# A change to a kernel

A Trainium2 kernel in raw Bass. Each change is traced through the code before it is run; then its result is given, and at the end why.

## The inputs

From the reference program:

~~~python
D_MODEL = 1024
BATCH = 1
SEQ = 256
DEPTH = 2
HEAD_DIM = 64
MOBA_HEADS = 8
SWA_HEADS = 8
SWA_KV_HEADS = 2
MOBA_WIDTH = MOBA_HEADS * HEAD_DIM
SWA_WIDTH = SWA_HEADS * HEAD_DIM
SWA_KV_WIDTH = SWA_KV_HEADS * HEAD_DIM
MIX_WIDTH = MOBA_WIDTH + SWA_WIDTH
IN_WIDTH = 3 * MOBA_WIDTH + SWA_WIDTH + 2 * SWA_KV_WIDTH
MOBA_BLOCK = 256
MOBA_TOPK = 3
MOBA_Q_CHUNK = 32
SWA_WINDOW = 128
D_FF = -(-8 * D_MODEL // (3 * 256)) * 256
ROPE_THETA = 10000.0
EPS = 1e-6
NEG_INF = -1e30
SPLIT_OFFSETS = [MOBA_WIDTH, 2 * MOBA_WIDTH, 3 * MOBA_WIDTH,
                 3 * MOBA_WIDTH + SWA_WIDTH, 3 * MOBA_WIDTH + SWA_WIDTH + SWA_KV_WIDTH]
kernel_name = "hymba_moba_swa_sink_sandwich_trunk"
_drawn_inputs = setup_inputs
def setup_inputs(seed: int = 0) -> dict:
    key = jax.random.key(seed)
    ks = jax.random.split(key, 16)
    f32 = jnp.float32
    def nrm(k, shape, scale):
        return jax.random.normal(k, shape, f32) * scale
    def gain(k, width):
        return 1.0 + 0.05 * jax.random.normal(k, (DEPTH, width), f32)
    return {
        "x": jax.random.normal(ks[0], (BATCH, SEQ, D_MODEL), f32),
        "w_in": nrm(ks[1], (DEPTH, D_MODEL, IN_WIDTH), D_MODEL ** -0.5),
        "b_in": nrm(ks[2], (DEPTH, IN_WIDTH), 0.02),
        "w_out": nrm(ks[3], (DEPTH, MIX_WIDTH, D_MODEL), MIX_WIDTH ** -0.5),
        "g_attn_pre": gain(ks[4], D_MODEL),
        "g_attn_post": gain(ks[5], D_MODEL),
        "g_moba_out": gain(ks[6], MOBA_WIDTH),
        "g_swa_out": gain(ks[7], SWA_WIDTH),
        "attn_sinks": nrm(ks[8], (DEPTH, SWA_HEADS), 0.5),
        "g_ffn_pre": gain(ks[9], D_MODEL),
        "g_ffn_post": gain(ks[10], D_MODEL),
        "w_gate": nrm(ks[11], (DEPTH, D_MODEL, D_FF), D_MODEL ** -0.5),
        "w_up": nrm(ks[12], (DEPTH, D_MODEL, D_FF), D_MODEL ** -0.5),
        "w_down": nrm(ks[13], (DEPTH, D_FF, D_MODEL), D_FF ** -0.5),
    }
def setup_inputs(seed=0):
    import zlib
    import numpy as np
    out = dict(_drawn_inputs(seed))
    spreads = {}
    factors = {'attn_sinks': 3.348}
    for name, (base, spread) in spreads.items():
        noise = np.random.default_rng([zlib.crc32(name.encode()), seed]).standard_normal(out[name].shape)
        drawn = base * np.exp(spread * noise) if base else spread * noise
        out[name] = __import__('jax').numpy.asarray(drawn.astype(out[name].dtype))
    for name, factor in factors.items():
        out[name] = (out[name] * factor).astype(out[name].dtype)
    return out
~~~

## The kernel

This version passes the check below. Parts that the changes do not touch are left out, as marked.

~~~python
from contextlib import ExitStack
import concourse.bass as bass
from concourse import mybir
F32 = mybir.dt.float32
F32R = mybir.dt.float32r
BF16 = mybir.dt.bfloat16
ACT = mybir.ActivationFunctionType
ALU = mybir.AluOpType
AX = mybir.AxisListType
P = 128
D = 1024
T = 2
SEQ = P * T
HEAD = 64
HEADS = 8
GROUP = HEADS * HEAD
KV = 2 * HEAD
IN = 4 * GROUP + 2 * KV
FF = 2816
BANK = 512
SCALE = HEAD ** -0.5
EPS = 1e-6
NEG = -1e30
MOBA, SWA = 0, 1
BLOCK = 2048
BLOCKS = [("in", 0, 8, 3 * GROUP + GROUP, 256)]
for col in (3 * GROUP, GROUP, 0, 2 * GROUP):
    BLOCKS += [("in", k, 4, col, BANK) for k in (0, 4)]
FIRST_OUT = len(BLOCKS)
BLOCKS += [("out", k, 4, col, BANK) for k in (4, 0) for col in (0, BANK)]
FIRST_FFN = len(BLOCKS)
FFN_CHUNKS = -(-FF // BANK)
# ... lines 33 to 35 left out
FIRST_DOWN = len(BLOCKS)
KF = FF // P
KF_OWN = 20
BLOCKS += [("down", k, 2, 0, D) for k in range(0, KF, 2)]
NB = len(BLOCKS)
PROJ_COLS = [(4 * GROUP, 256), (3 * GROUP, BANK), (GROUP, BANK), (0, BANK), (2 * GROUP, BANK)]
RAW = 3
SLOTS = 4
SKIP_AT = 38
def slot(b, slots=SLOTS):
    return b % slots if b < SKIP_AT else (b - NB) % slots
def before(b, slots=SLOTS):
    c = b - 1
    while slot(c % NB, slots) != slot(b, slots):
        c -= 1
    return c
def freed_by(b):
    needs = [max(before(x) for x in range(c + 1)) for c in range(NB)]
    return [c for c in range(NB) if needs[c] == b]
def completes(b, t):
    m, k0, nk, col, n = BLOCKS[b]
    if m == "down":
        return [("down", t, c) for c in range(2)] if k0 + nk == KF else []
    if m == "out":
        return [("out", t, col // BANK)] if k0 == 0 else []
    if k0 + nk < D // P:
        return []
    return [("proj", (b + 1) // 2, t)] if m == "in" else [(m, col // BANK, t)]
ROUNDS = [(0, (0, 1, 2, 3)), (1, (0, 1)), (1, (2, 3))]
class Order:
    def __init__(self, names):
        self.names = list(names)
        self.at = {n: i for i, n in enumerate(self.names)}
        self.n = len(self.names)
        self.said = 0
    def tick(self, name):
        assert self.names[self.said % self.n] == name, (self.names[self.said % self.n], name)
        self.said += 1
    def before(self, L, name):
        return L * self.n + self.at[name]
    def done(self, L, name):
        return L * self.n + self.at[name] + 1
HOLDS = [[] for _ in range(8)]
# ... lines 79 to 103 left out
BANK_OF = {name: b for b in range(8) for name in HOLDS[b]}
def trunk(nc, x_in, w_in, b_in, w_out, g_attn_pre, g_attn_post, g_moba, g_swa, sinks_in,
          g_ffn_pre, g_ffn_post, w_gate, w_up, w_down, cos_in, sin_in, out):
    depth = w_in.shape[0]
    weights = {"in": w_in, "out": w_out, "gate": w_gate, "up": w_up, "down": w_down}
    with ExitStack() as ctx:
        def sb(name, shape, dt=F32):
            return ctx.enter_context(nc.sbuf_tensor(name, shape, dt))
        def sem(name):
            return ctx.enter_context(nc.semaphore(name))
# ... lines 114 to 121 left out
        gain_b = sb("gain_b", [P, D])
# ... lines 123 to 130 left out
        silu = [work[:, 6 + t, :] for t in range(T)]
# ... lines 132 to 146 left out
        ss_y, rstd_y = norms[:, 4:8].rearrange("p (t c) -> p t c", t=T), norms[:, 8:10]
# ... lines 148 to 151 left out
        bank = [ctx.enter_context(nc.psum_tensor(f"bank{b}", [P, BANK], F32)) for b in range(8)]
# ... lines 153 to 160 left out
        places_free = sem("places_free")
        out_done = sem("out_done")
        const_ready = sem("const_ready")
        hi_ready = sem("hi_ready")
        lo_ready = sem("lo_ready")
        block_used = sem("block_used")
        full = [sem(f"full{b}") for b in range(8)]
        drained = [sem(f"drained{b}") for b in range(8)]
        hiT_ready = sem("hiT_ready")
        x_ready = sem("x_ready")
        rows_ready = sem("rows_ready")
        squares_x = sem("squares_x")
        rstd_x_ready = sem("rstd_x_ready")
        squares_y = sem("squares_y")
        rstd_y_ready = sem("rstd_y_ready")
        rotated = sem("rotated")
        max_ready = sem("max_ready")
        sink_arg_ready = sem("sink_arg_ready")
        sink_exp_ready = sem("sink_exp_ready")
        probsT_used = sem("probsT_used")
        o_ready = sem("o_ready")
        rstd_o_ready = sem("rstd_o_ready")
        o_scaled = sem("o_scaled")
        eps_added = sem("eps_added")
        pool_step = sem("pool_step")
        dve_step = sem("dve_step")
        HELD = [Order(names) for names in HOLDS]
        RAW_IN = [Order([b for b in range(NB) if slot(b, RAW) == n]) for n in range(RAW)]
        USED = Order([b for b in range(NB) if not completes(b, T - 1)])
        tiles = [(ph, t) for ph in range(2) for t in range(T)]
        X_READY, ROWS, SQ_X, R_X, R_Y = (Order(tiles) for _ in range(5))
        SQ_Y = Order([(ph, t, c) for ph, t in tiles for c in range(2)])
        groups = [(SWA, 0), (SWA, 1), (MOBA, 0), (MOBA, 1)]
        O_READY, R_O, O_SCALED = (Order(groups) for _ in range(3))
        ROTATED = Order([(0, 0), (1, 0), (0, 1), (1, 1), (2, 0), (2, 1), (3, 0), (3, 1)])
        rounds = [(g, r) for g in (SWA, MOBA) for r in range(3)]
        MAX = Order(rounds)
        PV = Order([(g, r, j) for g, r in rounds for j in range(2) if r == 1 or j == 0])
        SINK_ARG, SINK_EXP = Order([0, 1]), Order([0, 1])
        HIT = Order([("ht", 0, 0, 0), ("ht", 0, 0, 1), ("ht", 0, 1, 0), ("ht", 0, 1, 1), ("mix", SWA, 0),
                     ("mix", SWA, 1), ("mix", MOBA, 0), ("mix", MOBA, 1), ("ht", 1, 0, 0), ("ht", 1, 0, 1),
                     ("ht", 1, 1, 0), ("ht", 1, 1, 1)] + [("ft", c, t) for c in range(FFN_CHUNKS) for t in range(T)])
        def transposed(name):
            if name[0] == "ht":
                return actT, 4 * name[3], 4, name[2]
            if name[0] == "mix":
                return actT, 4 * name[1], 4, name[2]
            if 4 * name[1] < KF_OWN:
                return fT, 4 * name[1], 4, name[2]
            return actT, 4 * name[1] - KF_OWN, KF - 4 * name[1], name[2]
        def tokens(t):
            return slice(t * P, (t + 1) * P)
        def broadcast(row, width):
            return row.rearrange("(a n) -> a n", a=1).broadcast_to([P, width])
        block = ctx.enter_context(nc.Block())
        @block.sync
        def _(sp):
            def place_free(sem, count):
                sp.wait_ge(sem, count)
                sp.sem_inc(places_free, 1)
            def load_block(L, b, wait=True):
                m, k, nk, col, n = BLOCKS[b]
                r = slot(b, RAW)
                if wait:
                    place_free(lo_ready, L * NB + before(b, RAW) + 1)
                sp.dma_start(raw[:, r, :].rearrange("p (k n) -> p k n", k=nk),
                             weights[m][L, k * P:(k + nk) * P, col:col + n].rearrange("(k p) n -> p k n", p=P)
                             ).then_inc(raw_in[r], 16)
            def load_bias(L, ci):
                col, n = PROJ_COLS[ci]
                sp.dma_start(bias[:, ci % 2, 0:n], broadcast(b_in[L, col:col + n], n)).then_inc(bias_in[ci % 2], 16)
            def load_sinks(L):
                sp.dma_start(sinks[:].rearrange("p j i -> p (j i)"), broadcast(sinks_in[L], HEADS)
                             ).then_inc(sinks_loaded, 16)
            def projected(L, ci, t):
                name = ("proj", ci, t)
                place_free(drained[BANK_OF[name]], HELD[BANK_OF[name]].done(L, name) + 1)
            sp.dma_start(x[:, 0, :], x_in[0, 0:P, :]).then_inc(x_in_done[0], 16)
            sp.dma_start(gain_a[:], broadcast(g_attn_pre[0], D)).then_inc(gain_a_in, 16)
            load_block(0, 0, wait=False)
            load_block(0, 1, wait=False)
            load_block(0, 2, wait=False)
            load_bias(0, 0)
            sp.dma_start(x[:, 1, :], x_in[0, P:SEQ, :]).then_inc(x_in_done[1], 16)
            load_block(0, 3)
            sp.dma_start(cos[:], cos_in.rearrange("(t p) n -> p t n", p=P)).then_inc(tables_in, 16)
            sp.dma_start(sin[:], sin_in.rearrange("(t p) n -> p t n", p=P)).then_inc(tables_in, 16)
            load_sinks(0)
            load_bias(0, 1)
            for L in range(depth):
                for b in range(RAW + 1, NB):
                    load_block(L, b)
                    if b == 6:
                        place_free(rows_ready, ROWS.done(L, (0, 1)))
                        sp.dma_start(gain_a[:, 0:GROUP], broadcast(g_moba[L], GROUP)).then_inc(gain_a_in, 16)
                        sp.dma_start(gain_a[:, GROUP:D], broadcast(g_swa[L], GROUP)).then_inc(gain_a_in, 16)
                        sp.dma_start(gain_b[:], broadcast(g_attn_post[L], D)).then_inc(gain_b_in, 16)
                    if b == 7:
                        projected(L, 0, 1)
# ... lines 260 to 266 left out
                    if b == 15:
                        projected(L, 4, 1)
                        sp.dma_start(gain_ffn, broadcast(g_ffn_pre[L], D)).then_inc(gain_ffn_in, 16)
                    if b == 24:
                        place_free(x_ready, X_READY.done(L, (0, 1)))
                        sp.dma_start(gain_b[:], broadcast(g_ffn_post[L], D)).then_inc(gain_b_in, 16)
                if L < depth - 1:
                    following = L + 1
                    place_free(rows_ready, ROWS.done(L, (1, 1)))
                    sp.dma_start(gain_a[:], broadcast(g_attn_pre[following], D)).then_inc(gain_a_in, 16)
                    load_bias(following, 0)
                    load_bias(following, 1)
                    load_sinks(following)
                    for b in range(RAW + 1):
                        load_block(following, b)
            for t in range(T):
                sp.wait_ge(x_ready, X_READY.done(depth - 1, (1, t)))
                sp.dma_start(out[0, tokens(t), :], x[:, t, :]).then_inc(out_done, 16)
            sp.wait_ge(out_done, 16 * T)
        @block.gpsimd
        def _(pool):
            for b in range(8):
                pool.sem_inc(drained[b], 1)
            pool.sem_inc(block_used, USED.n)
            nc.gpsimd.memset(ident[:], 0.0).then_inc(const_ready, 1)
            nc.gpsimd.memset(masks[:], 0.0).then_inc(const_ready, 1)
            nc.gpsimd.memset(minus_half, -0.5).then_inc(const_ready, 1)
            nc.gpsimd.memset(eps, EPS).then_inc(const_ready, 1)
            pool.wait_ge(const_ready, 4)
            nc.gpsimd.affine_select(out=ident[:], in_=ident[:], compare_op=ALU.not_equal, fill=1.0, base=0,
                                    pattern=[[-1, P]], channel_multiplier=1).then_inc(const_ready, 1)
            for n in (1, 3):
                nc.gpsimd.affine_select(out=masks[:, n, :], in_=masks[:, n, :], compare_op=ALU.is_ge, fill=NEG,
                                        base=0, pattern=[[-1, P]], channel_multiplier=1).then_inc(const_ready, 1)
            nc.gpsimd.affine_select(out=masks[:, 2, :], in_=masks[:, 2, :], compare_op=ALU.is_gt, fill=NEG,
                                    base=0, pattern=[[1, P]], channel_multiplier=-1).then_inc(const_ready, 1)
            PER_LAYER = 20
            n_step = [0]
            def link(L, ins):
                n_step[0] += 1
                ins.then_inc(pool_step, 1)
                pool.wait_ge(pool_step, n_step[0])
            def rotate(L, ci, t):
                if ci == 0:
                    src = stage[t][:, 0:KV].rearrange("p (j i d) -> p j i d", j=2, i=1)
                    dst = roped[t][:, 0:KV].rearrange("p (i j d) -> p j i d", j=2, i=1)
                else:
                    src = stage[t].rearrange("p (j i d) -> p j i d", j=2, i=4)
                    dst = roped[t].rearrange("p (i j d) -> p j i d", j=2, i=4)
                n = src.shape[2]
                half = HEAD // 2
                c = cos[:, t, :].unsqueeze(1).unsqueeze(1).broadcast_to([P, 2, n, half])
# ... lines 319 to 321 left out
                x1, x2 = src[:, :, :, 0:half], src[:, :, :, half:HEAD]
                pool.wait_ge(drained[BANK_OF["proj", ci, t]],
                             HELD[BANK_OF["proj", ci, t]].done(L, ("proj", ci, t)) + 1)
                if ci:
                    b = BANK_OF["qk", ci - 1, t]
                    pool.wait_ge(full[b], HELD[b].done(L, ("qk", ci - 1, t)))
                if (ci, t) != ROTATED.names[0]:
                    pool.wait_ge(rotated, ROTATED.before(L, (ci, t)))
                nc.gpsimd.tensor_tensor(dst[:, :, :, 0:half], x1, c, ALU.mult)
                nc.gpsimd.tensor_tensor(tmp[0], x2, s, ALU.mult)
                nc.gpsimd.tensor_tensor(dst[:, :, :, half:HEAD], x2, c, ALU.mult)
                link(L, nc.gpsimd.tensor_tensor(tmp[1], x1, s, ALU.mult))
# ... lines 334 to 337 left out
            def rms_x(L, ph, t):
                pool.wait_ge(squares_x, SQ_X.done(L, (ph, t)))
                nc.gpsimd.tensor_tensor(ss_x[:, t:t + 1], ss_x[:, t:t + 1], eps, ALU.add).then_inc(eps_added, 1)
                pool.wait_ge(eps_added, R_X.done(L, (ph, t)))
                nc.gpsimd.tensor_tensor(rstd_x[:, t:t + 1], ss_x[:, t:t + 1], minus_half, ALU.pow
                                        ).then_inc(rstd_x_ready, 1)
                R_X.tick((ph, t))
            def rms_y(L, ph, t):
                pool.wait_ge(squares_y, SQ_Y.done(L, (ph, t, 0)))
                link(L, nc.gpsimd.tensor_tensor(ss_y[:, t, 0:1], ss_y[:, t, 0:1], eps, ALU.add))
                pool.wait_ge(squares_y, SQ_Y.done(L, (ph, t, 1)))
                link(L, nc.gpsimd.tensor_tensor(ss_y[:, t, 0:1], ss_y[:, t, 0:1], ss_y[:, t, 1:2], ALU.add))
                nc.gpsimd.tensor_tensor(rstd_y[:, t:t + 1], ss_y[:, t, 0:1], minus_half, ALU.pow
                                        ).then_inc(rstd_y_ready, 1)
                R_Y.tick((ph, t))
            def rms_o(L, g, t):
                b = BANK_OF["pv", g, t]
                pool.wait_ge(drained[b], HELD[b].done(L, ("pv", g, t)) + 1)
                link(L, nc.gpsimd.tensor_tensor(ss_o[:, t:t + 1], ss_o[:, t:t + 1], eps, ALU.add))
                nc.gpsimd.tensor_tensor(rstd_o[:, t:t + 1], ss_o[:, t:t + 1], minus_half, ALU.pow
                                        ).then_inc(rstd_o_ready, 1)
                R_O.tick((g, t))
# ... lines 360 to 363 left out
            for L in range(depth):
# ... lines 365 to 371 left out
                rotate(L, 3, 0)
                rotate(L, 3, 1)
                rms_o(L, SWA, 1)
                rms_o(L, MOBA, 0)
                rms_o(L, MOBA, 1)
                rms_y(L, 0, 0)
                rms_x(L, 1, 0)
                rms_y(L, 0, 1)
                rms_x(L, 1, 1)
                rms_y(L, 1, 0)
                if L < depth - 1:
                    rms_x(L + 1, 0, 0)
                rms_y(L, 1, 1)
                if L < depth - 1:
                    rms_x(L + 1, 0, 1)
                assert n_step[0] == (L + 1) * PER_LAYER, n_step
        @block.scalar
        def _(act):
            def hi(L, b, wait=True):
                r = slot(b, RAW)
                act.wait_ge(raw_in[r], RAW_IN[r].done(L, b) * 16)
                last = before(b)
                if last < 0 and completes(last % NB, T - 1):
                    pass
                elif completes(last % NB, T - 1):
                    name = completes(last, T - 1)[-1]
                    act.wait_ge(full[BANK_OF[name]], HELD[BANK_OF[name]].done(L, name))
                elif wait:
                    act.wait_ge(block_used, USED.done(L, last % NB) + (USED.n if last >= 0 else 0))
                nc.scalar.activation(w["h"][:, slot(b), :], raw[:, r, :], ACT.Copy).then_inc(hi_ready, 1)
            def after(L, b):
                for c in freed_by(b):
                    hi(L, c)
            def hiT(L, name):
                b = BANK_OF[name]
                dst, k, nk, t = transposed(name)
                act.wait_ge(full[b], HELD[b].done(L, name))
                nc.scalar.activation(dst["h"][:, k:k + nk, tokens(t)],
                                     bank[b][:, 0:nk * P].rearrange("p (k n) -> p k n", k=nk), ACT.Copy
                                     ).then_inc(hiT_ready, 1)
                HIT.tick(name)
            def sum_x(L, ph, t):
                nc.scalar.activation(junk[ph][t], x[:, t, :], ACT.Square, scale=D ** -0.5,
                                     accum_out=ss_x[:, t:t + 1]).then_inc(squares_x, 1)
                SQ_X.tick((ph, t))
            def sum_y(L, ph, t, halves=(0, 1)):
                for c in halves:
                    name = ("down" if ph else "out", t, c)
                    b = BANK_OF[name]
                    act.wait_ge(full[b], HELD[b].done(L, name))
                    nc.scalar.activation(y[t][:, c, :], bank[b][:], ACT.Square, scale=D ** -0.5,
                                         accum_out=ss_y[:, t, c:c + 1]).then_inc(squares_y, 1)
                    SQ_Y.tick((ph, t, c))
            def keep_qk(L, ci, t):
                b = BANK_OF["qk", ci, t]
                act.wait_ge(full[b], HELD[b].done(L, ("qk", ci, t)))
                dst = (kT[SWA], qT[SWA], kT[MOBA], qT[MOBA])[ci]
                n = dst.shape[1]
                nc.scalar.activation(dst[:, :, tokens(t)], bank[b][:, 0:n * P].rearrange("p (i n) -> p i n", i=n),
                                     ACT.Copy).then_inc(drained[b], 1)
            def exps(L, g, r):
                t, pairs = ROUNDS[r]
                keys = P * (t + 1)
                act.wait_ge(max_ready, MAX.done(L, (g, r)))
                for j in range(2):
                    if (g, r) != (SWA, 0):
                        pg, pr = rounds[rounds.index((g, r)) - 1]
                        act.wait_ge(full[4 + j], HELD[4 + j].done(L, ("pt", pg, pr, j)))
                    for n, i in enumerate(pairs):
                        last = nc.scalar.activation(probs[:, j, n * keys:(n + 1) * keys],
                                                    bank[4 + j][:, n * keys:(n + 1) * keys], ACT.Exp,
                                                    bias=neg_max[:, g, t, j, i:i + 1], scale=1.0,
                                                    accum_out=row_sum[:, g, t, j, i:i + 1])
                    last.then_inc(drained[4 + j], 1)
            def keep_probsT(L, g, r):
                act.wait_ge(full[4], HELD[4].done(L, ("pt", g, r, 0)))
                if (g, r) != (SWA, 0):
                    pg, pr = rounds[rounds.index((g, r)) - 1]
                    act.wait_ge(probsT_used, PV.done(L, (pg, pr, 0)))
                nc.scalar.activation(probsT[:, 0, :], bank[4][:], ACT.Copy).then_inc(drained[4], 1)
            def sink_exps(L, t):
                act.wait_ge(sink_arg_ready, SINK_ARG.done(L, t))
                nc.scalar.activation(sink_exp[:], sink_exp[:], ACT.Exp).then_inc(sink_exp_ready, 1)
                SINK_EXP.tick(t)
            def sum_o(L, g, t):
                b = BANK_OF["pv", g, t]
                act.wait_ge(o_ready, O_READY.done(L, (g, t)))
                nc.scalar.activation(bank[b][:], o[t], ACT.Square, scale=GROUP ** -0.5, accum_out=ss_o[:, t:t + 1]
                                     ).then_inc(drained[b], 1)
            def silus(L, c, t):
                n = min(BANK, FF - c * BANK)
                b = BANK_OF["gate", c, t]
                act.wait_ge(full[b], HELD[b].done(L, ("gate", c, t)))
                if c == 0:
                    act.wait_ge(rstd_x_ready, R_X.done(L, (1, t)))
                else:
                    bu = BANK_OF["up", c - 1, t]
                    act.wait_ge(drained[bu], HELD[bu].done(L, ("up", c - 1, t)) + 1)
                nc.scalar.activation(silu[t][:, 0:n], bank[b][:, 0:n], ACT.Silu, scale=rstd_x[:, t:t + 1]
                                     ).then_inc(drained[b], 1)
            act.wait_ge(x_in_done[0], 16)
            sum_x(0, 0, 0)
# ... lines 474 to 481 left out
            for L in range(depth):
# ... lines 483 to 524 left out
                hiT(L, ("mix", MOBA, 1))
                act.wait_ge(x_ready, X_READY.done(L, (0, 0)))
                sum_x(L, 1, 0)
                after(L, 10)
# ... lines 529 to 533 left out
                after(L, 12)
                act.wait_ge(x_ready, X_READY.done(L, (0, 1)))
                sum_x(L, 1, 1)
                hiT(L, ("ht", 1, 1, 0))
# ... lines 538 to 558 left out
                sum_y(L, 1, 0)
                if L < depth - 1:
                    hi(L + 1, 0)
                    act.wait_ge(x_ready, X_READY.done(L, (1, 0)))
                    sum_x(L + 1, 0, 0)
                    hiT(L + 1, ("ht", 0, 0, 0))
                    hiT(L + 1, ("ht", 0, 0, 1))
                    hi(L + 1, 1)
                    hi(L + 1, 2)
                sum_y(L, 1, 1)
                if L < depth - 1:
                    hi(L + 1, 3)
                    act.wait_ge(x_ready, X_READY.done(L, (1, 1)))
                    sum_x(L + 1, 0, 1)
        @block.vector
        def _(dve):
            PER_LAYER = 12
            n_step = [0]
            def link(L, ins):
                n_step[0] += 1
                ins.then_inc(dve_step, 1)
                dve.wait_ge(dve_step, n_step[0])
            def lo(L, b):
                dve.wait_ge(hi_ready, L * NB + b + 1)
                nc.vector.tensor_tensor(w["l"][:, slot(b), :], raw[:, slot(b, RAW), :],
                                        w["h"][:, slot(b), :].bitcast(F32), ALU.subtract).then_inc(lo_ready, 1)
            def after(L, b):
                for c in freed_by(b):
                    lo(L, c)
            def loT(L, name):
                b = BANK_OF[name]
                dst, k, nk, t = transposed(name)
                dve.wait_ge(hiT_ready, HIT.done(L, name))
                nc.vector.tensor_tensor(dst["l"][:, k:k + nk, tokens(t)],
                                        bank[b][:, 0:nk * P].rearrange("p (k n) -> p k n", k=nk),
                                        dst["h"][:, k:k + nk, tokens(t)].bitcast(F32), ALU.subtract
                                        ).then_inc(drained[b], 1)
            def scale_rows(L, ph, t):
                if ph == 0:
                    dve.wait_ge(gain_a_in, (L * 3 + 1) * 16)
                else:
                    dve.wait_ge(gain_ffn_in, (L + 1) * 16)
                gain = gain_ffn if ph else gain_a[:]
                nc.vector.tensor_tensor(y[t].rearrange("p a n -> p (a n)"), x[:, t, :], gain, ALU.mult
                                        ).then_inc(rows_ready, 1)
                ROWS.tick((ph, t))
            def project(L, ci, t):
                b = BANK_OF["proj", ci, t]
                n = PROJ_COLS[ci][1]
                if t == 0:
                    dve.wait_ge(bias_in[ci % 2], (L * (3 - ci % 2) + ci // 2 + 1) * 16)
                if ci == 0:
                    dve.wait_ge(rstd_x_ready, R_X.done(L, (0, t)))
                dve.wait_ge(full[b], HELD[b].done(L, ("proj", ci, t)))
                if 0 < ci < 4:
                    dve.wait_ge(rotated, ROTATED.done(L, (ci - 1, t)))
                dst = v[MOBA][:, t, :] if ci == 4 else stage[t][:, 0:n]
                if ci == 0:
                    n = KV
                    nc.vector.scalar_tensor_tensor(v[SWA][:, t, :], bank[b][:, KV:2 * KV], rstd_x[:, t:t + 1],
                                                   bias[:, 0, KV:2 * KV], ALU.mult, ALU.add)
                nc.vector.scalar_tensor_tensor(dst[:, 0:n], bank[b][:, 0:n], rstd_x[:, t:t + 1],
                                               bias[:, ci % 2, 0:n], ALU.mult, ALU.add).then_inc(drained[b], 1)
            def maxima(L, g, r):
                t, pairs = ROUNDS[r]
                n = len(pairs)
                i = slice(pairs[0], pairs[0] + n)
                keys = P * (t + 1)
                if t == 0:
                    mask = masks[:, 1:2, :]
                else:
                    mask = masks[:, 0:2, :] if g == MOBA else masks[:, 2:4, :]
                mask = mask.rearrange("p a n -> p (a n)")
                if g == SWA and r == 0:
                    dve.wait_ge(sinks_loaded, (L + 1) * 16)
                for j in range(2):
                    dve.wait_ge(full[4 + j], HELD[4 + j].done(L, ("scores", g, r, j)))
                    for q, head in enumerate(pairs):
                        own = bank[4 + j][:, q * keys:(q + 1) * keys]
                        ins = nc.vector.tensor_tensor_reduce(
                            own, own, mask, SCALE, sinks[:, j, head:head + 1] if g == SWA else NEG,
                            ALU.add, ALU.max, top[:, j, head:head + 1])
                link(L, ins)
                nc.vector.tensor_scalar(neg_max[:, g, t, :, i], top[:, :, i], -1.0, None, ALU.mult
                                        ).then_inc(max_ready, 1)
                MAX.tick((g, r))
                if g == SWA and r != 1:
                    dve.wait_ge(max_ready, MAX.done(L, (g, r)))
                    nc.vector.tensor_tensor(sink_exp[:], sinks[:], neg_max[:, g, t, :, :], ALU.add
                                            ).then_inc(sink_arg_ready, 1)
                    SINK_ARG.tick(t)
            def keep_probsT(L, g, r):
                dve.wait_ge(full[5], HELD[5].done(L, ("pt", g, r, 1)))
                if (g, r) != (SWA, 0):
                    pg, pr = rounds[rounds.index((g, r)) - 1]
                    if pr != 1:
                        dve.wait_ge(full[7], HELD[7].done(L, ("pv", pg, ROUNDS[pr][0])))
                    else:
                        dve.wait_ge(probsT_used, PV.done(L, (pg, pr, 1)))
                nc.vector.tensor_copy(probsT[:, 1, :], bank[5][:]).then_inc(drained[5], 1)
            def normalise(L, g, t):
                b = BANK_OF["pv", g, t]
                sums = row_sum[:, g, t, :, :].rearrange("p j i -> p (j i)")
                dve.wait_ge(full[b], HELD[b].done(L, ("pv", g, t)))
                if g == SWA:
                    dve.wait_ge(sink_exp_ready, SINK_EXP.done(L, t))
                    link(L, nc.vector.tensor_tensor(sums, sums, sink_exp[:].rearrange("p j i -> p (j i)"), ALU.add))
                link(L, nc.vector.reciprocal(sums, sums))
                nc.vector.tensor_tensor(o[t].rearrange("p (h d) -> p h d", h=HEADS),
                                        bank[b][:].rearrange("p (h d) -> p h d", h=HEADS),
                                        sums.unsqueeze(2).broadcast_to([P, HEADS, HEAD]), ALU.mult
                                        ).then_inc(o_ready, 1)
                O_READY.tick((g, t))
            def scale_o(L, g, t):
                if (g, t) == (SWA, 0):
                    dve.wait_ge(gain_a_in, (L * 3 + 3) * 16)
                dve.wait_ge(rstd_o_ready, R_O.done(L, (g, t)))
                nc.vector.scalar_tensor_tensor(o[t], o[t], rstd_o[:, t:t + 1], gain_a[:, g * GROUP:(g + 1) * GROUP],
                                               ALU.mult, ALU.mult).then_inc(o_scaled, 1)
                O_SCALED.tick((g, t))
            def scale_y(L, ph, t):
                for c in range(2):
                    name = ("down" if ph else "out", t, c)
                    b = BANK_OF[name]
                    if (t, c) == (0, 0):
                        dve.wait_ge(gain_b_in, (L * 2 + ph + 1) * 16)
                    dve.wait_ge(squares_y, SQ_Y.done(L, (ph, t, c)))
                    nc.vector.tensor_tensor(y[t][:, c, :], bank[b][:], gain_b[:, c * BANK:(c + 1) * BANK], ALU.mult
                                            ).then_inc(drained[b], 1)
            def update_x(L, ph, t):
                b = BANK_OF["down" if ph else "out", t, 1]
                dve.wait_ge(drained[b], HELD[b].done(L, ("down" if ph else "out", t, 1)) + 1)
                dve.wait_ge(rstd_y_ready, R_Y.done(L, (ph, t)))
                nc.vector.scalar_tensor_tensor(x[:, t, :], y[t].rearrange("p a n -> p (a n)"), rstd_y[:, t:t + 1],
                                               x[:, t, :], ALU.mult, ALU.add).then_inc(x_ready, 1)
                X_READY.tick((ph, t))
            def swiglu(L, c, t):
                n = min(BANK, FF - c * BANK)
                b = BANK_OF["up", c, t]
                dve.wait_ge(full[b], HELD[b].done(L, ("up", c, t)))
                bg = BANK_OF["gate", c, t]
                dve.wait_ge(drained[bg], HELD[bg].done(L, ("gate", c, t)) + 1)
                if c:
                    bt = BANK_OF["ft", c - 1, t]
                    dve.wait_ge(full[bt], HELD[bt].done(L, ("ft", c - 1, t)))
                nc.vector.scalar_tensor_tensor(f[t][:, 0:n], bank[b][:, 0:n], rstd_x[:, t:t + 1], silu[t][:, 0:n],
                                               ALU.mult, ALU.mult).then_inc(drained[b], 1)
            dve.wait_ge(x_in_done[0], 16)
            scale_rows(0, 0, 0)
            loT(0, ("ht", 0, 0, 0))
            lo(0, 0)
            loT(0, ("ht", 0, 0, 1))
            lo(0, 1)
            lo(0, 2)
            dve.wait_ge(x_in_done[1], 16)
            scale_rows(0, 0, 1)
            for L in range(depth):
                project(L, 0, 0)
                lo(L, 3)
                project(L, 1, 0)
                loT(L, ("ht", 0, 1, 0))
                loT(L, ("ht", 0, 1, 1))
                project(L, 0, 1)
                after(L, 0)
                after(L, 1)
                maxima(L, SWA, 0)
                project(L, 1, 1)
                after(L, 2)
                keep_probsT(L, SWA, 0)
                after(L, 3)
                project(L, 2, 0)
                normalise(L, SWA, 0)
                project(L, 2, 1)
                maxima(L, SWA, 1)
                after(L, 4)
                keep_probsT(L, SWA, 1)
                project(L, 3, 0)
                maxima(L, SWA, 2)
                scale_o(L, SWA, 0)
                keep_probsT(L, SWA, 2)
                after(L, 5)
                project(L, 3, 1)
                after(L, 6)
                normalise(L, SWA, 1)
                maxima(L, MOBA, 0)
                project(L, 4, 0)
                scale_o(L, SWA, 1)
                loT(L, ("mix", SWA, 0))
                keep_probsT(L, MOBA, 0)
                after(L, 7)
                normalise(L, MOBA, 0)
                maxima(L, MOBA, 1)
                project(L, 4, 1)
                loT(L, ("mix", SWA, 1))
                keep_probsT(L, MOBA, 1)
                scale_o(L, MOBA, 0)
                after(L, 8)
                loT(L, ("mix", MOBA, 0))
                maxima(L, MOBA, 2)
                keep_probsT(L, MOBA, 2)
                normalise(L, MOBA, 1)
                scale_y(L, 0, 0)
                scale_o(L, MOBA, 1)
                update_x(L, 0, 0)
                loT(L, ("mix", MOBA, 1))
                dve.wait_ge(x_ready, X_READY.done(L, (0, 0)))
                scale_rows(L, 1, 0)
                after(L, 9)
# ... lines 767 to 771 left out
                update_x(L, 0, 1)
                dve.wait_ge(x_ready, X_READY.done(L, (0, 1)))
                scale_rows(L, 1, 1)
                after(L, 12)
# ... lines 776 to 794 left out
                loT(L, ("ft", FFN_CHUNKS - 1, 0))
                after(L, FIRST_DOWN)
                loT(L, ("ft", FFN_CHUNKS - 1, 1))
                for b in range(FIRST_DOWN + 1, NB - 4):
                    after(L, b)
                scale_y(L, 1, 0)
                update_x(L, 1, 0)
                if L < depth - 1:
                    dve.wait_ge(x_ready, X_READY.done(L, (1, 0)))
                    scale_rows(L + 1, 0, 0)
                    lo(L + 1, 0)
                    loT(L + 1, ("ht", 0, 0, 0))
                    loT(L + 1, ("ht", 0, 0, 1))
                    lo(L + 1, 1)
                    lo(L + 1, 2)
                scale_y(L, 1, 1)
                update_x(L, 1, 1)
                if L < depth - 1:
                    dve.wait_ge(x_ready, X_READY.done(L, (1, 1)))
                    scale_rows(L + 1, 0, 1)
                assert n_step[0] == (L + 1) * PER_LAYER, n_step
        @block.tensor
        def _(pe):
            def claim(L, name):
                b = BANK_OF[name]
                HELD[b].tick(name)
                pe.wait_ge(drained[b], HELD[b].before(L, name) + 1)
                return bank[b]
            def landed(L, name):
                b = BANK_OF[name]
                pe.wait_ge(drained[b], HELD[b].done(L, name) + 1)
            def multiply(L, t, b, halves=(0, 1)):
                m, k0, nk, col, n = BLOCKS[b]
                first = k0 == (4 if m == "out" else 0)
                final = completes(b, t)
                if m == "in":
                    names = [("proj", (b + 1) // 2, t)]
                elif m == "down":
                    names = [("down", t, c) for c in range(2)]
                elif m == "out":
                    names = [("out", t, col // BANK)]
                else:
                    names = [(m, col // BANK, t)]
                if halves[0] == 0:
                    if t == 0:
                        pe.wait_ge(lo_ready, L * NB + b + 1)
                    if first:
                        for name in names:
                            claim(L, name)
                left, at = (fT, k0) if m == "down" else (actT, k0)
                if m == "down" and k0 >= KF_OWN:
                    left, at = actT, k0 - KF_OWN
                n = min(n, BANK)
                right = {s: w[s][:, slot(b), :].rearrange("p (k n) -> p k n", k=nk) for s in "hl"}
                steps = [(k, s, r, name) for k in range(halves[0] * nk // 2, (halves[-1] + 1) * nk // 2)
                         for s, r in (("h", "h"), ("h", "l"), ("l", "h")) for name in names]
                if final:
                    steps.sort(key=lambda step: names.index(step[3]))
                for k, s, r, name in steps:
                    c = name[2] if m == "down" else 0
                    ins = nc.tensor.matmul(bank[BANK_OF[name]][:, 0:n], left[s][:, at + k, tokens(t)],
                                           right[r][:, k, c * BANK:c * BANK + n],
                                           start=first and k == 0 and (s, r) == ("h", "h"),
                                           stop=name in final and k == nk - 1 and (s, r) == ("l", "h"))
                    if name in final and k == nk - 1 and (s, r) == ("l", "h"):
                        ins.then_inc(full[BANK_OF[name]], 1)
                if t == T - 1 and halves[-1] == 1 and not final:
                    ins.then_inc(block_used, 1)
                    USED.tick(b)
            def transpose(L, name, src, n):
                out_ = claim(L, name)
                for q in range(n):
                    ins = nc.tensor.transpose(out_[:, q * P:(q + 1) * P], src(q), ident[:])
                ins.then_inc(full[BANK_OF[name]], 1)
            def rows(L, ph, t):
                pe.wait_ge(rows_ready, ROWS.done(L, (ph, t)))
                for half in range(2):
                    transpose(L, ("ht", ph, t, half), lambda q: y[t][:, half, q * P:(q + 1) * P], 4)
            def qk(L, ci, t):
                pe.wait_ge(rotated, ROTATED.done(L, (ci, t)))
                transpose(L, ("qk", ci, t), lambda q: roped[t][:, q * P:(q + 1) * P], 1 if ci == 0 else 4)
            def scores(L, g, r):
                t, pairs = ROUNDS[r]
                keys = P * (t + 1)
                last_q, last_k = (("qk", 1, t), ("qk", 0, t)) if g == SWA else (("qk", 3, t), ("qk", 2, t))
                for name in (last_q, last_k):
                    landed(L, name)
                for j in range(2):
                    claim(L, ("scores", g, r, j))
                for n, i in enumerate(pairs):
                    for j in range(2):
                        side = slice(j * HEAD, (j + 1) * HEAD)
                        last = n == len(pairs) - 1
                        ins = nc.tensor.matmul(bank[4 + j][:, n * keys:(n + 1) * keys], qT[g][side, i, tokens(t)],
                                               kT[g][side, i if g == MOBA else 0, 0:keys], start=n == 0, stop=last)
                        if last:
                            ins.then_inc(full[4 + j], 1)
            def probs_transposed(L, g, r, j):
                pe.wait_ge(drained[4 + j], HELD[4 + j].done(L, ("scores", g, r, j)) + 1)
                transpose(L, ("pt", g, r, j), lambda q: probs[:, j, q * P:(q + 1) * P], 4)
            def values(L, g, r, j):
                t, pairs = ROUNDS[r]
                if r < 2 and j == 0:
                    claim(L, ("pv", g, t))
                landed(L, ("pt", g, r, j))
                b = BANK_OF["pv", g, t]
                blocks = t + 1
                if j == 0:
                    ci = 0 if g == SWA else 4
                    landed(L, ("proj", ci, t))
                for n, i in enumerate(pairs):
                    h = 4 * j + i
                    cols = slice(h * HEAD, (h + 1) * HEAD) if g == MOBA else slice(j * HEAD, (j + 1) * HEAD)
                    for kb in range(blocks):
                        at = (n * blocks + kb) * P
                        ins = nc.tensor.matmul(bank[b][:, h * HEAD:(h + 1) * HEAD], probsT[:, j, at:at + P],
                                               v[g][:, kb, cols], start=kb == 0, stop=kb == blocks - 1)
                if j == 1 and r != 1:
                    ins.then_inc(full[b], 1)
                else:
                    ins.then_inc(probsT_used, 1)
                    PV.tick((g, r, j))
            def mix(L, g, t):
                pe.wait_ge(o_scaled, O_SCALED.done(L, (g, t)))
                transpose(L, ("mix", g, t), lambda q: o[t][:, q * P:(q + 1) * P], 4)
            def f_transposed(L, c, t):
                b = BANK_OF["up", c, t]
                pe.wait_ge(drained[b], HELD[b].done(L, ("up", c, t)) + 1)
                transpose(L, ("ft", c, t), lambda q: f[t][:, q * P:(q + 1) * P], min(4, KF - 4 * c))
            def rows_landed(L, ph, t):
                for half in range(2):
                    landed(L, ("ht", ph, t, half))
            pe.wait_ge(const_ready, 8)
            rows(0, 0, 0)
            for L in range(depth):
                rows_landed(L, 0, 0)
                multiply(L, 0, 0)
                multiply(L, 0, 1)
                multiply(L, 0, 2)
                rows(L, 0, 1)
                qk(L, 0, 0)
                multiply(L, 0, 3)
                rows_landed(L, 0, 1)
                multiply(L, 1, 0)
                qk(L, 1, 0)
                multiply(L, 1, 1)
                multiply(L, 1, 2)
                scores(L, SWA, 0)
                multiply(L, 1, 3)
                qk(L, 0, 1)
                multiply(L, 0, 4, (0,))
                probs_transposed(L, SWA, 0, 0)
                multiply(L, 0, 4, (1,))
                probs_transposed(L, SWA, 0, 1)
                multiply(L, 1, 4, (0,))
                values(L, SWA, 0, 0)
                values(L, SWA, 0, 1)
# ... lines 952 to 954 left out
                multiply(L, 0, 5)
                multiply(L, 0, 6, (0,))
                probs_transposed(L, SWA, 1, 0)
                probs_transposed(L, SWA, 1, 1)
                qk(L, 2, 0)
                multiply(L, 0, 6, (1,))
                values(L, SWA, 1, 0)
                values(L, SWA, 1, 1)
                scores(L, SWA, 2)
                multiply(L, 1, 5)
                qk(L, 2, 1)
                multiply(L, 1, 6, (0,))
                probs_transposed(L, SWA, 2, 0)
                probs_transposed(L, SWA, 2, 1)
                multiply(L, 1, 6, (1,))
                values(L, SWA, 2, 0)
                values(L, SWA, 2, 1)
                multiply(L, 0, 7)
                qk(L, 3, 0)
                multiply(L, 0, 8, (0,))
                scores(L, MOBA, 0)
                qk(L, 3, 1)
                multiply(L, 0, 8, (1,))
                multiply(L, 1, 7, (0,))
                mix(L, SWA, 0)
                multiply(L, 1, 7, (1,))
                probs_transposed(L, MOBA, 0, 0)
                probs_transposed(L, MOBA, 0, 1)
                multiply(L, 1, 8, (0,))
                values(L, MOBA, 0, 0)
                multiply(L, 1, 8, (1,))
                values(L, MOBA, 0, 1)
                scores(L, MOBA, 1)
# ... lines 988 to 1056 left out
def kernel(**inputs):
# ... lines 1058 to 1069 left out
    args = [nc.dram_tensor("in_" + n, a.shape, mybir.dt.from_np(a.dtype), kind="ExternalInput").ap()
            for n, a in arrays.items()]
    args.append(nc.dram_tensor("out", (1, SEQ, D), F32, kind="ExternalOutput").ap())
# ... lines 1073 to 1076 left out
~~~

## The check

Each version is built for the chip and then run in the instruction-level simulator with its race detector on. The run must end, and the outputs must be finite and agree with the reference within bounds. A version can fail by a data race, a semaphore race, a deadlock, NaN or inf, wrong values, a read of memory that it has not written, or a refusal by the build. The simulator fills memory that was never written with NaN and refuses most reads of bytes that still belong to an earlier tile.

## Change 1, to the kernel above

~~~diff
--- before.py
+++ after.py
@@ -182,6 +182,7 @@
         rstd_o_ready = sem("rstd_o_ready")
         o_scaled = sem("o_scaled")
         eps_added = sem("eps_added")
+        half_ready = sem("half_ready")
         pool_step = sem("pool_step")
         dve_step = sem("dve_step")
         HELD = [Order(names) for names in HOLDS]
@@ -279,10 +280,13 @@
                     load_sinks(following)
                     for b in range(RAW + 1):
                         load_block(following, b)
-            for t in range(T):
-                sp.wait_ge(x_ready, X_READY.done(depth - 1, (1, t)))
-                sp.dma_start(out[0, tokens(t), :], x[:, t, :]).then_inc(out_done, 16)
-            sp.wait_ge(out_done, 16 * T)
+            sp.wait_ge(x_ready, X_READY.done(depth - 1, (1, 0)))
+            sp.dma_start(out[0, tokens(0), :], x[:, 0, :]).then_inc(out_done, 16)
+            for c in range(2):
+                sp.wait_ge(half_ready, c + 1)
+                cols = slice(c * BANK, (c + 1) * BANK)
+                sp.dma_start(out[0, tokens(1), cols], x[:, 1, cols]).then_inc(out_done, 16)
+            sp.wait_ge(out_done, 16 * 3)
         @block.gpsimd
         def _(pool):
             for b in range(8):
@@ -692,6 +696,15 @@
                 nc.vector.scalar_tensor_tensor(x[:, t, :], y[t].rearrange("p a n -> p (a n)"), rstd_y[:, t:t + 1],
                                                x[:, t, :], ALU.mult, ALU.add).then_inc(x_ready, 1)
                 X_READY.tick((ph, t))
+            def finish_x():
+                name = ("down", 1, 1)
+                b = BANK_OF[name]
+                dve.wait_ge(drained[b], HELD[b].done(depth - 1, name) + 1)
+                dve.wait_ge(rstd_y_ready, R_Y.done(depth - 1, (1, 1)))
+                for c in range(2):
+                    cols = slice(c * BANK, (c + 1) * BANK)
+                    nc.vector.scalar_tensor_tensor(x[:, 1, cols], y[1][:, c, :], rstd_y[:, 1:2], x[:, 1, cols],
+                                                   ALU.mult, ALU.add).then_inc(half_ready, 1)
             def swiglu(L, c, t):
                 n = min(BANK, FF - c * BANK)
                 b = BANK_OF["up", c, t]
@@ -720,13 +733,13 @@
                 loT(L, ("ht", 0, 1, 1))
                 project(L, 0, 1)
                 after(L, 0)
+                project(L, 1, 1)
+                maxima(L, SWA, 0)
                 after(L, 1)
-                maxima(L, SWA, 0)
-                project(L, 1, 1)
                 after(L, 2)
                 keep_probsT(L, SWA, 0)
+                project(L, 2, 0)
                 after(L, 3)
-                project(L, 2, 0)
                 normalise(L, SWA, 0)
                 project(L, 2, 1)
                 maxima(L, SWA, 1)
@@ -736,8 +749,8 @@
                 maxima(L, SWA, 2)
                 scale_o(L, SWA, 0)
                 keep_probsT(L, SWA, 2)
+                project(L, 3, 1)
                 after(L, 5)
-                project(L, 3, 1)
                 after(L, 6)
                 normalise(L, SWA, 1)
                 maxima(L, MOBA, 0)
@@ -808,8 +821,10 @@
                     lo(L + 1, 1)
                     lo(L + 1, 2)
                 scale_y(L, 1, 1)
-                update_x(L, 1, 1)
-                if L < depth - 1:
+                if L == depth - 1:
+                    finish_x()
+                else:
+                    update_x(L, 1, 1)
                     dve.wait_ge(x_ready, X_READY.done(L, (1, 1)))
                     scale_rows(L + 1, 0, 1)
                 assert n_step[0] == (L + 1) * PER_LAYER, n_step
@@ -932,8 +947,8 @@
                 multiply(L, 0, 1)
                 multiply(L, 0, 2)
                 rows(L, 0, 1)
+                multiply(L, 0, 3)
                 qk(L, 0, 0)
-                multiply(L, 0, 3)
                 rows_landed(L, 0, 1)
                 multiply(L, 1, 0)
                 qk(L, 1, 0)
@@ -967,9 +982,10 @@
                 probs_transposed(L, SWA, 2, 0)
                 probs_transposed(L, SWA, 2, 1)
                 multiply(L, 1, 6, (1,))
+                multiply(L, 0, 7, (0,))
                 values(L, SWA, 2, 0)
                 values(L, SWA, 2, 1)
-                multiply(L, 0, 7)
+                multiply(L, 0, 7, (1,))
                 qk(L, 3, 0)
                 multiply(L, 0, 8, (0,))
                 scores(L, MOBA, 0)
~~~

### Trace

**1. Hunks in order.**
- New semaphore `half_ready`.
- SP tail: one whole-row output DMA for t=0 and two 512-column DMAs for t=1. The final `out_done` wait becomes 48.
- DVE: new `finish_x`, touching `x[:,1]`, `y[1]`, `rstd_y` and `half_ready`.
- DVE: `project(1,1)` goes ahead of `maxima(SWA,0)`, and `after(1)` goes behind both. `project(2,0)` goes ahead of `after(3)`.
- DVE: `project(3,1)` goes ahead of `after(5)`.
- DVE tail: the last layer calls `finish_x` in place of `update_x(1,1)`.
- PE: `multiply(0,3)` goes ahead of `qk(0,0)`.
- PE: `multiply(0,7)` is split, with its first half ahead of `values(SWA,2,·)`.

**2. Output tail: counts.** With depth 2, `X_READY.done(1,(1,0))` is 1·4+2+1 = 7. The calls to `update_x` increment `x_ready` four times in layer 0 and three times in layer 1, so 7 is reached exactly at tile (1,0). Does anyone still want 8? The printed waits for tile (1,1), on ACT and DVE, sit under `if L < depth - 1`, where `update_x` still runs; SP's old wait is gone. `half_ready` gets two increments from one engine, whose queue is strict FIFO, so 1 means half 0 and 2 means half 1. `out_done` gets 3·16 = 48, and only the full 48 is awaited, so the Trainium skill's warning about intermediate values of a shared DMA semaphore does not bite.

**3. Output tail: bytes.** The first small DMA reads `x[:,1,0:512]` while DVE may be writing `x[:,1,512:1024]`: disjoint. The DRAM destinations are also disjoint: rows 0–127, then rows 128–255 in two column halves. Shapes are [128,512] on both sides.

Each `scalar_tensor_tensor` takes `y[1][:, c, :]` of [128,512], a [128,1] scalar and `x[:,1,cols]`, all in SBUF from partition 0. Its output equals its in1 address for address, as in `update_x`.

Who wrote `y[1]`? `scale_y(1,1)` wrote both halves, c=0 then c=1. The wait on `drained` for ("down",1,1) with `done + 1` covers the second write, and the first is older on the same FIFO queue. `rstd_y[:,1:2]` is covered by `R_Y.done(1,(1,1))`, which Pool raises after both squares. The two added instructions share no bytes that either one writes.

**4. The missing tick.** `X_READY.tick((1,1))` no longer runs in the last layer. `tick` asserts only the order of names, and no tick follows. Whether the unprinted PE tail or the lines near `kernel` compare `said` with a total cannot be seen; no printed line does.

**5. DVE `project(1,1)` earlier.** Its waits are `full` for ("proj",1,1) and `ROTATED.done(L,(0,1))`. The bank is filled by `multiply(1,2)`, which PE issues ahead of `scores(SWA,0)`. Blocks 0, 1 and 2 have `lo` already.

Rotation (0,1) needs (1,0) first. That needs `project(1,0)` and `full` of qk(0,0), and rotation (0,1) itself needs `project(0,1)`; both projects precede it on DVE. Does any of this need lo(5), now later? `freed_by(1)` is [5], and block 5 is first read by `multiply(0,5)`, long after. Raw slot 5%3=2 holds back only block 8. hi(8) in turn waits on block 4's use, finished on PE after the first probability transposes, so it cannot be needed before `maxima(SWA,0)`. The overwrite of `stage[1]` stays guarded by rotated (0,1). No cycle comes from these waits.

**6. DVE `project(2,0)` before lo(7).** proj(2,0) completes in `multiply(0,4,(1,))`. PE issues that before `probs_transposed(SWA,0,1)`, which the preceding `keep_probsT(SWA,0)` has awaited. Rotation (1,0) is older than the awaited (0,1). Block 7 is first used much later. Closed.

**7. DVE `project(3,1)` before lo(9).** `multiply(1,6,(1,))` supplies it; block 6's `lo` is `after(2)`, already past. Rotated (2,1) is itself awaited by PE's `qk(2,1)`, ahead of that multiply. Block 9 is the first "out" block, which the printed PE sequence has not reached. The order of `lo` calls stays 4, 5, 6, 7, 8, 9, so the `lo_ready` counts still name their blocks.

**8. PE `multiply(0,3)` before `qk(0,0)`.** Block 3 is ("in",0,4,512,512), so it claims ("proj",2,0). Its `lo(L,3)` follows only `project(0,0)` on DVE. Two questions remain.

If proj(2,0) and qk(0,0) shared a bank, `tick` would assert on the swapped order. `HOLDS` is left out, so this cannot be settled.

If they differ, `claim` waits for the previous holder's drain. The DVE drains of earlier holders (`project(0,0)`, `project(1,0)`, `loT` of ht(0,1,·)) need rotated (0,0), which does not wait on qk(0,0) since ci is 0. Only an ACT order with `keep_qk(0,0)` ahead of `hiT` for ht(0,1,·), together with a shared bank, would form a cycle; those ACT lines are also left out. `qk(0,0)` remains ahead of `rows_landed(L,0,1)`, so that wait cannot close a cycle through it.

**9. PE split of `multiply(0,7)`.** Half (0,) covers k=0,1 and half (1,) covers k=2,3; the claim and the `lo_ready` wait occur only in the first. `start` fires once, at k=0, and block 7 is not final, so no signal is lost.

Between the halves, `values(SWA,2,·)` writes `pv`, which DVE's `full[7]` wait places in bank 7. It makes no claim, because r=2 fails `r < 2`, so no `tick` order changes even if banks were shared. Would proj(4,0) be in bank 7 too? Its old claim followed these values, and its new claim would wait on the drain of pv(SWA,1), a deadlock; the bank is again unprinted. That would have stalled the old PE stream on normalise and sum_o immediately, so it is a weak suspicion.

lo(7) is `after(3)`, ahead of `normalise(SWA,0)`, so it is available. If proj(4,0) follows proj(3,1) in a bank, `project(3,1)` drains it without needing values(SWA,2).

**10. Weighing.** No printed line gives a fault. The riskiest new access is the DMA of `x[:,1,0:512]` beside DVE's second half, closed by `sp.wait_ge(half_ready, c + 1)` and the disjoint columns. What remains is unprinted: the bank table against the moved claims (a build assertion or a deadlock), and ACT's order. The forecast is a pass, with deadlock as the leading alternative.

Verdict before the run: it passes the check (chance of passing: 83 in 100).

### Result

The version passed the check. It also gave the right result on a Trainium2 chip.

## Why change 1 passed

A near version failed with a data race:

~~~text
PsumBankConflict: PSUM bank conflict (core 0): Activation READ(bank0) and the earlier DVE READ(bank0) both use PSUM bank 0, partitions 0-31, and nothing orders them: the earlier instruction is DVE instruction #402 and engine Activation is only synchronized with DVE instructions through #398.
Prior Instruction I-2102 : DVE TensorTensor wait:S[full0]>=22 out=[dt.float32@work_set+2048:[[5632, 128], [1, 512]]] in=[dt.float32@bank0_set:[[512, 128], [1, 512]], dt.float32@gain_b_set:[[1024, 128], [1, 512]]] op=AluOpType.mult  update:S[drained0]++1
[cut]
~~~

From that version to this one (the hunks that bear on the fault; 4 others are left out):

~~~diff
--- before.py
+++ after.py
@@ -695,17 +697,12 @@
                                                x[:, t, :], ALU.mult, ALU.add).then_inc(x_ready, 1)
                 X_READY.tick((ph, t))
-            def finish_half(c):
-                name = ("down", 1, c)
+            def finish_x():
+                name = ("down", 1, 1)
                 b = BANK_OF[name]
-                dve.wait_ge(full[b], HELD[b].done(depth - 1, name))
-                nc.vector.tensor_tensor(y[1][:, c, :], bank[b][:], gain_b[:, c * BANK:(c + 1) * BANK], ALU.mult
-                                        ).then_inc(drained[b], 1)
-                if c == 0:
-                    return
+                dve.wait_ge(drained[b], HELD[b].done(depth - 1, name) + 1)
                 dve.wait_ge(rstd_y_ready, R_Y.done(depth - 1, (1, 1)))
-                dve.wait_ge(drained[b], HELD[b].done(depth - 1, name) + 1)
-                for q in range(2):
-                    cols = slice(q * BANK, (q + 1) * BANK)
-                    nc.vector.scalar_tensor_tensor(x[:, 1, cols], y[1][:, q, :], rstd_y[:, 1:2], x[:, 1, cols],
+                for c in range(2):
+                    cols = slice(c * BANK, (c + 1) * BANK)
+                    nc.vector.scalar_tensor_tensor(x[:, 1, cols], y[1][:, c, :], rstd_y[:, 1:2], x[:, 1, cols],
                                                    ALU.mult, ALU.add).then_inc(half_ready, 1)
             def swiglu(L, c, t):
@@ -824,12 +821,12 @@
                     lo(L + 1, 1)
                     lo(L + 1, 2)
+                scale_y(L, 1, 1)
                 if L == depth - 1:
-                    finish_half(0)
-                    finish_half(1)
+                    finish_x()
                 else:
-                    scale_y(L, 1, 1)
                     update_x(L, 1, 1)
                     dve.wait_ge(x_ready, X_READY.done(L, (1, 1)))
                     scale_rows(L + 1, 0, 1)
+                assert n_step[0] == (L + 1) * PER_LAYER, n_step
         @block.tensor
         def _(pe):
~~~

The easiest place to break was the last tile's tail, where ACT and DVE both read the PSUM banks of ("down", 1, 0) and ("down", 1, 1). `sum_y` reads each bank for its Square after a wait on `full`. The call `scale_y(L, 1, 1)` stays ahead of the last-layer branch, and inside it `dve.wait_ge(squares_y, SQ_Y.done(L, (ph, t, c)))` holds DVE until that Square has completed. `finish_x` then touches only SBUF.

The near version replaced that call in the last layer by `finish_half`, whose bank read waited only on `full[b]`, the same signal that releases ACT. The message shows it: DVE TensorTensor with `wait:S[full0]>=22`, reading `bank0_set` and the first half of `gain_b_set`, so likely c=0. ACT's read of bank0 was ordered with DVE only through #398, not #402. The message names no ACT instruction; likely it is `sum_y`'s Square.

The deciding rule is in the message and the Trainium skill's PSUM page: ScalarE and VectorE may not access one bank and quadrant at once, two reads included. The two output halves are safe: `half_ready` reaches c + 1 in DVE's FIFO order, and the other half's columns are disjoint.

The trace in hindsight. The forecast was right. Step 3 decided the tail: it keeps `scale_y(1,1)` before `finish_x`, but names only SBUF order and never the `squares_y` wait that separates ACT's and DVE's bank reads, so the near version's risk was only partly closed.

Step 5, "holds back only block 8": false; SP's wait for block 8 also stops every later SP command, from block 9 on. Step 8, "need rotated (0,0)": false for `project(0,0)`, whose ci is 0; `project(1,0)` does wait on it. Its "Only an ACT order" is too narrow: `multiply(0,3)` also waits for `lo(L,3)`, which waits for ACT's `hi` of block 3, so in layer 0 `keep_qk(0,0)` ahead of that `hi` would close a cycle with no shared bank.

Steps 4, 8 and 9 rested on left-out lines, and step 9's stall remark was a guess. The pass settles them: no unseen total check fails, the swapped claims share no bank, since `tick` would assert, and no deadlock arises.

To carry over. When a Vector tail is rewritten to read a PSUM bank that ScalarE also reads, check that one of the two engines waits on the other's completion; both waiting only on the matmul's `full` leaves the two reads unordered.
